# A change to a kernel

A Trainium2 kernel in Tile. Each change is traced through the code before it is run; then its result is given, and at the end why.

## The inputs

From the reference program:

~~~python
D_MODEL = 1024
BATCH = 1
SEQ = 2048
DEPTH = 1
GLA_HEADS = 4
GLA_DK = 64
GLA_DV = 128
GLA_QK_WIDTH = GLA_HEADS * GLA_DK
GLA_WIDTH = GLA_HEADS * GLA_DV
GATE_RANK = 16
GATE_NORMALIZER = 16.0
CHUNK = 64
CONV_WIDTH = D_MODEL // 2
CONV_GROUPS = 8
CONV_K = 3
MIX_WIDTH = GLA_WIDTH + CONV_WIDTH
D_FF = int(math.ceil(8 * D_MODEL / 3 / 256) * 256)
NORM_EPS = 1e-6
COL_Q = GLA_QK_WIDTH
COL_K = GLA_QK_WIDTH
COL_V = GLA_WIDTH
COL_G = GLA_WIDTH
COL_A = GATE_RANK
COL_CB = CONV_WIDTH
COL_CC = CONV_WIDTH
COL_CH = CONV_WIDTH
IN_COLS = COL_Q + COL_K + COL_V + COL_G + COL_A + COL_CB + COL_CC + COL_CH
kernel_name = "hymba_gla_shortconv_block"
_drawn_inputs = setup_inputs
def setup_inputs(seed: int = 0) -> dict:
    key = jax.random.key(seed)
    ks = jax.random.split(key, 16)
    f32 = jnp.float32
    n = lambda k, shape, scale: (jax.random.normal(k, shape, f32) * scale)
    return {
        "x": n(ks[0], (BATCH, SEQ, D_MODEL), 1.0),
        "norm1_g": 1.0 + n(ks[1], (DEPTH, D_MODEL), 0.02),
        "w_in": n(ks[2], (DEPTH, D_MODEL, IN_COLS), D_MODEL ** -0.5),
        "w_gate_up": n(ks[3], (DEPTH, GATE_RANK, GLA_QK_WIDTH), GATE_RANK ** -0.5),
        "b_gate": n(ks[4], (DEPTH, GLA_QK_WIDTH), 0.01),
        "gla_norm_g": 1.0 + n(ks[5], (DEPTH, GLA_DV), 0.02),
        "conv_w": n(ks[6], (DEPTH, CONV_K, CONV_WIDTH), CONV_K ** -0.5),
        "w_out": n(ks[7], (DEPTH, MIX_WIDTH, D_MODEL), MIX_WIDTH ** -0.5),
        "norm2_g": 1.0 + n(ks[8], (DEPTH, D_MODEL), 0.02),
        "w_ffn_gate": n(ks[9], (DEPTH, D_MODEL, D_FF), D_MODEL ** -0.5),
        "w_ffn_up": n(ks[10], (DEPTH, D_MODEL, D_FF), D_MODEL ** -0.5),
        "w_ffn_down": n(ks[11], (DEPTH, D_FF, D_MODEL), D_FF ** -0.5),
        "norm_f_g": 1.0 + n(ks[12], (D_MODEL,), 0.02),
    }
def setup_inputs(seed=0):
    import zlib
    import numpy as np
    out = dict(_drawn_inputs(seed))
    spreads = {}
    factors = {'b_gate': 8.0, 'gla_norm_g': 6.834, 'norm2_g': 4.98, 'norm_f_g': 2.887}
    for name, (base, spread) in spreads.items():
        noise = np.random.default_rng([zlib.crc32(name.encode()), seed]).standard_normal(out[name].shape)
        drawn = base * np.exp(spread * noise) if base else spread * noise
        out[name] = __import__('jax').numpy.asarray(drawn.astype(out[name].dtype))
    for name, factor in factors.items():
        out[name] = (out[name] * factor).astype(out[name].dtype)
    return out
~~~

## The kernel

This version passes the check below.

~~~python
from contextlib import ExitStack
from itertools import chain
import concourse.bass as bass
import concourse.tile as tile
from concourse import mybir
from concourse._compat import with_exitstack
from concourse.masks import make_identity
F32 = mybir.dt.float32
F32R = mybir.dt.float32r
U32 = mybir.dt.uint32
AF = mybir.ActivationFunctionType
ALU = mybir.AluOpType
PSUM = bass.MemoryType.PSUM
DRAM = bass.MemoryType.DRAM
P = 128
D = 1024
SEQ = 2048
PB = 512
NB = SEQ // PB
KD = D // P
PT = PB // P
HEADS = 4
DFF = 2816
NF = DFF // P
EPS = 1e-6
PRODUCTS = [
    ("A11", "B11"), ("S2", "T2"), ("S1", "T1"), ("S3", "T3"),
    ("A12", "B21"), ("A22", "T4"), ("S4", "B22"),
]
C_G1, C_G2, C_GF, C_BG, C_GN, C_CW = 0, 8, 16, 24, 26, 27
N_SMALL = 39
@with_exitstack
def tile_hymba_block(ctx, tc, x, xt, win, wa, wgu, wout, wffn, wdown, wdown_first, small, out):
    nc = tc.nc
    act, dve, pool, pe = nc.scalar, nc.vector, nc.gpsimd, nc.tensor
    def pool_of(name, bufs, **kw):
        return ctx.enter_context(tc.tile_pool(name=name, bufs=bufs, **kw))
    const = pool_of("const", 1)
    opp = pool_of("opp", 28)
    rawp = pool_of("rawp", 2)
    wqp = pool_of("wqp", 4)
    tp = pool_of("tp", 9)
    bx = pool_of("bx", 11)
    tiny = pool_of("tiny", 2)
    ps = pool_of("ps", 8, space=PSUM)
    dram = pool_of("dram", 1, space=DRAM)
    ident = const.tile([P, P], F32, name="ident")
    make_identity(nc, ident)
    ones = const.tile([P, P], F32, name="ones")
    dve.memset(ones[:], 1.0)
    mask = const.tile([P, 2, P], F32, name="mask")
    dve.memset(mask[:], 1.0)
    pool.affine_select(
        out=mask[:], in_=mask[:], compare_op=ALU.is_ge, fill=0.0, base=0,
        pattern=[[0, 2], [1, P]], channel_multiplier=-1,
    )
    one_t = ones[:, 0:1]
    sml = const.tile([P, N_SMALL], F32, name="sml")
    nc.sync.dma_start(sml[:], small)
    wgu_sb = const.tile([P, 256], F32, name="wgu_sb")
    wa_sb = const.tile([P, KD, 32], F32, name="wa_sb")
    scores = const.tile([P, HEADS, P], F32, name="scores")
    dve.memset(scores[:], 0.0)
    carry = const.tile([P, HEADS, P], F32, name="carry")
    dve.memset(carry[:], 0.0)
    state = [const.tile([P, P], F32, name=f"state{i}") for i in range(2)]
    halo = const.tile([P, 4, 2], F32, name="halo")
    dve.memset(halo[:], 0.0)
    def scratch(name, n):
        return [
            [dram.tile([P, PB], F32, name=f"{name}{b}_{i}") for i in range(n)] for b in range(NB)
        ]
    s_kq, s_d, s_v, s_g = scratch("sk", 4), scratch("sd", 2), scratch("sv", 4), scratch("sg", 4)
    s_mix, s_x1 = scratch("sm", 4), scratch("sx", KD)
    s_act = [
        [
            {n: dram.tile([P, PB], F32, name=f"sa{half}_{m}_{n}") for _, n in PRODUCTS}
            for m in range(NF // 2)
        ]
        for half in range(2)
    ]
    s_gla = [dram.tile([P, HEADS, PB], F32, name=f"sgla{b}") for b in range(NB)]
    s_rb = [dram.tile([P, PB], F32, name=f"srb{b}") for b in range(NB)]
    def col(c):
        return sml[:, c : c + 1]
    def bank(name="mm"):
        return ps.tile([P, PB], F32, name=name, tag="mm")
    def tt(name):
        return tp.tile([P, PB], F32, name=name, tag="t")
    def bt(name, shape=(P, PB)):
        return bx.tile(list(shape), F32, name=name, tag="b")
    def load(dst, src):
        return nc.sync.dma_start(dst, src)
    def store(dst, src):
        nc.scalar.dma_start(dst, src)
    last_hi = []
    def split(src, hi, lo):
        last_hi[:] = [act.activation(hi, src, AF.Copy)]
        return dve.tensor_tensor(lo, src, hi.bitcast(F32), ALU.subtract)
    def rsqrt(y, v, l, y0):
        act.activation(l, v, AF.Ln)
        act.activation(y0, l, AF.Exp, scale=-0.5)
        dve.tensor_tensor(l, y0, y0, ALU.mult)
        dve.scalar_tensor_tensor(l, l, -0.5, v, ALU.mult, ALU.mult)
        dve.scalar_tensor_tensor(y, l, 1.5, y0, ALU.add, ALU.mult)
    def column_rstd(ssq, n):
        tot = bank("tot")
        pe.matmul(tot[:], ones[:], ssq[:], start=True, stop=True)
        finish_rstd(ssq, tot, n)
        return ssq
    def finish_rstd(v, tot, n):
        l, y0 = bt("l"), bt("y0")
        dve.tensor_scalar(v[:], tot[:], 1.0 / n, EPS, ALU.mult, ALU.add)
        rsqrt(v[:], v[:], l[:], y0[:])
    background = []
    pace = [0]
    def step():
        while background:
            try:
                next(background[0])
                return
            except StopIteration:
                background.pop(0)
    def tick():
        pace[0] += 1
        if pace[0] % 2 == 0:
            step()
    def drain_background(until=lambda: False):
        while background and not until():
            step()
    def split_op(src):
        o = opp.tile([P, 2, PB], F32R, name="op", tag="op")
        split(src, o[:, 0, :], o[:, 1, :])
        return o
    def no_operands():
        return {b: [] for _, b in PRODUCTS}
    def build(quad, ops):
        def put(n, src):
            ops[n].append(split_op(src[:]))
        for k in range(4):
            b11 = quad(k, 0)
            put("B11", b11)
            b12 = quad(k, 1)
            t1 = bt("t1")
            pool.tensor_tensor(t1[:], b12[:], b11[:], ALU.subtract)
            put("T1", t1)
            b21 = quad(k + 4, 0)
            put("B21", b21)
            b22 = quad(k + 4, 1)
            pool.tensor_tensor(t1[:], b22[:], t1[:], ALU.subtract)
            put("T2", t1)
            pool.tensor_tensor(b12[:], b22[:], b12[:], ALU.subtract)
            put("T3", b12)
            pool.tensor_tensor(t1[:], t1[:], b21[:], ALU.subtract)
            put("T4", t1)
            put("B22", b22)
            yield
    def build_first(quad, w, later):
        ops = {b: [] for _, b in PRODUCTS}
        h, o = {}, {}
        quarters = ("A11", "A12"), ("A21", "A22")
        los = []
        for j in range(2):
            for r in range(2):
                o[r, j] = bank()
            for k in range(KD):
                with ExitStack() as stack:
                    if len(los) > 1:
                        stack.enter_context(tc.issue_after(los[-2].ins))
                    h[k, j] = quad(k, j)
                x = opp.tile([P, 2, PB], F32R, name="op", tag="op")
                los.append(split(h[k, j][:], x[:, 0, :], x[:, 1, :]))
                if (j, k) == (0, 3):
                    rbs[1] = column_rstd(later, D)
                name = ("B11", "B12")[j] if k < 4 else ("B21", "B22")[j]
                ops.setdefault(name, []).append(x)
                c = slice(k % 4 * P, (k % 4 + 1) * P)
                for r in range(2):
                    q = w[quarters[r][k // 4]]
                    pe.matmul(o[r, j][:], q[:, 0, c], x[:, 0, :], start=k == 0, stop=False)
                    pe.matmul(o[r, j][:], q[:, 0, c], x[:, 1, :], start=False, stop=False)
                    pe.matmul(o[r, j][:], q[:, 1, c], x[:, 0, :], start=False, stop=k == KD - 1)
        for k in range(4):
            t1 = bt("t1")
            b11, b12, b21, b22 = h[k, 0], h[k, 1], h[k + 4, 0], h[k + 4, 1]
            for n, y, a, b in (
                ("T1", t1, b12, b11), ("T2", t1, b22, t1), ("T3", b12, b22, b12), ("T4", t1, t1, b21)
            ):
                pool.tensor_tensor(y[:], a[:], b[:], ALU.subtract)
                ops[n].append(split_op(y[:]))
        return ops, [(r, j, o[r, j], True) for j in range(2) for r in range(2)]
    def weight_quarter(src):
        n = src.shape[-1]
        h = wqp.tile([P, 2, PB], F32R, name="wq", tag="wq")[:, :, 0:n]
        split(src, h[:, 0, :], h[:, 1, :])
        return h
    def raw_weights(src):
        n = src.shape[-1]
        raw = rawp.tile([P, 4 * PB], F32, name="raw", tag="raw")[:, 0 : 4 * n]
        raw = raw.rearrange("p (a n) -> p a n", a=4)
        load(raw, src)
        return raw
    def unit_weights(src):
        raw = raw_weights(src)
        n = src.shape[-1]
        a11, a12, a22, a21 = [raw[:, i, :] for i in range(4)]
        s1 = rawp.tile([P, PB], F32, name="s1", tag="s1", bufs=1)[:, 0:n]
        w = {"A11": weight_quarter(a11)}
        pool.tensor_tensor(s1, a21, a22, ALU.add)
        pool.tensor_tensor(a21, a11, a21, ALU.subtract)
        pool.tensor_tensor(a11, s1, a11, ALU.subtract)
        w["S2"] = weight_quarter(a11)
        w["S1"] = weight_quarter(s1)
        w["S3"] = weight_quarter(a21)
        w["A12"] = weight_quarter(a12)
        w["A22"] = weight_quarter(a22)
        pool.tensor_tensor(a12, a12, a11, ALU.subtract)
        w["S4"] = weight_quarter(a12)
        return w
    def product_step(o, w, op, k, first):
        n = len(op)
        c = slice(k * P, (k + 1) * P)
        wh, wl = w[:, 0, c], w[:, 1, c]
        xh, xl = op[k][:, 0, :], op[k][:, 1, :]
        pe.matmul(o[:], wh, xh, start=first and k == 0, stop=False, skip_group_check=True)
        pe.matmul(o[:], wh, xl, start=False, stop=False, skip_group_check=True)
        pe.matmul(o[:], wl, xh, start=False, stop=k == n - 1, skip_group_check=True)
    def unit(src, ops, wide=()):
        w = unit_weights(src)
        o = [None] * 7
        def mul(i, bank_of=None):
            if i in wide:
                return
            o[i] = bank() if bank_of is None else o[bank_of]
            n, m = PRODUCTS[i]
            for k in range(len(ops[m])):
                product_step(o[i], w[n], ops[m], k, bank_of is None)
            tick()
        for i in wide:
            o[i] = bank()
        for k in range(4 if wide else 0):
            for i in wide:
                n, m = PRODUCTS[i]
                product_step(o[i], w[n], ops[m], k, True)
            step()
        mul(0)
        p1 = tt("p1")
        act.activation(p1[:], o[0][:], AF.Copy)
        mul(1)
        u2 = tt("u2")
        dve.tensor_tensor(u2[:], o[1][:], p1[:], ALU.add)
        mul(2)
        if wide:
            mul(3)
            dve.tensor_tensor(p1[:], u2[:], o[3][:], ALU.add)
        else:
            mul(3, 1)
            dve.tensor_tensor(p1[:], o[1][:], p1[:], ALU.add)
        c22 = tt("c22")
        dve.tensor_tensor(c22[:], o[2][:], p1[:], ALU.add)
        if wide:
            dve.tensor_tensor(u2[:], u2[:], o[2][:], ALU.add)
            mul(4)
            c11 = tt("c11")
            act.activation(c11[:], o[0][:], AF.Copy)
            dve.tensor_tensor(c11[:], o[4][:], c11[:], ALU.add)
        else:
            mul(4, 0)
            c11 = o[0]
        mul(5)
        dve.tensor_tensor(p1[:], p1[:], o[5][:], ALU.subtract)
        mul(6, None if wide else 2)
        dve.tensor_tensor(u2[:], u2[:], o[6 if wide else 2][:], ALU.add)
        return [(0, 0, c11, not wide), (1, 1, c22, False), (1, 0, p1, False), (0, 1, u2, False)]
    def settled(c, in_psum):
        if not in_psum:
            return c
        s = tt("c11")
        act.activation(s[:], c[:], AF.Copy)
        return s
    def silu(c, in_psum):
        s = tt("sg") if in_psum else c
        act.activation(s[:], c[:], AF.Silu)
        return s
    rbs = {}
    def row_stats(b):
        ssq = tiny.tile([P, PT, 2], F32, name="ssq", tag="ssq")
        for t in range(PT):
            for e in range(2):
                xn = bt("xn")
                r0 = b * PB + t * P
                load(xn[:], x[r0 : r0 + P, e * PB : (e + 1) * PB])
                act.activation(xn[:], xn[:], AF.Square, accum_out=ssq[:, t, e : e + 1])
            yield
        v, l, y0 = [tiny.tile([P, PT], F32, name=n, tag=n) for n in ("msq", "rl", "ry")]
        dve.tensor_tensor(v[:], ssq[:, :, 0], ssq[:, :, 1], ALU.add)
        dve.tensor_scalar(v[:], v[:], 1.0 / D, EPS, ALU.mult, ALU.add)
        rsqrt(v[:], v[:], l[:], y0[:])
        rb_ps = bank("rb_ps")
        for t in range(PT):
            rep = tiny.tile([P, P], F32, name="rep", tag="rep")
            dve.tensor_copy(rep[:], v[:, t : t + 1].to_broadcast([P, P]))
            pe.transpose(rb_ps[:, t * P : (t + 1) * P], rep[:], ident[:])
        rb = bt("rb2")
        act.activation(rb[:], rb_ps[:], AF.Copy)
        store(s_rb[b][:], rb[:])
    raws, first_weights, last_load = {}, {}, []
    def first_stats():
        for j in range(2):
            for k in range(KD):
                h = bt("h") if j else tt("h")
                raws[j, k] = h
                last_load[:] = [load(h[:], xt[j, :, k, :])]
            if j == 0:
                raw = raw_weights(win[0])
        ssq = [tiny.tile([P, PB], F32, name="rb2", tag="rb") for _ in range(2)]
        for j in range(2):
            for k in range(KD):
                if k == 0:
                    act.activation(ssq[j][:], raws[j, k][:], AF.Square)
                else:
                    q = opp.tile([P, 2, PB], F32, name="q", tag="op")
                    act.activation(q[:, 0, :], raws[j, k][:], AF.Square)
                    add = pool if j else dve
                    add.tensor_tensor(ssq[j][:], ssq[j][:], q[:, 0, :], ALU.add)
            if j == 0:
                rbs[0] = column_rstd(ssq[0], D)
                for n, i in (("A11", 0), ("A21", 3), ("A12", 1), ("A22", 2)):
                    first_weights[n] = weight_quarter(raw[:, i, :])
        return ssq[1]
    def scaled(src, g, rb, h=None):
        if h is None:
            h = bt("h")
            load(h[:], src)
        dve.scalar_tensor_tensor(h[:], h[:], g, rb[:], ALU.mult, ALU.mult)
        return h
    def build_h(half, later):
        a = [bank("a_ps") for _ in range(2)]
        for j in range(2):
            b = 2 * half + j
            if half:
                rbs[b] = tiny.tile([P, PB], F32, name="rb2", tag="rb")
                load(rbs[b][:], s_rb[b][:])
        def quad(k, j):
            h = scaled(
                xt[2 * half + j, :, k, :], col(C_G1 + k), rbs[2 * half + j],
                raws.get((2 * half + j, k)),
            )
            p0 = 32 * (k % 4)
            pe.matmul(
                a[j][p0 : p0 + 32, :], wa_sb[:, k, :], h[:], start=k < 4, stop=k >= 4,
                tile_position=(0, p0), skip_group_check=True,
            )
            return h
        first = None
        if half == 0:
            ops, first = build_first(quad, first_weights, later)
        else:
            ops = no_operands()
            for _ in build(quad, ops):
                pass
        a_sb = [bt("a_sb") for _ in range(2)]
        for j in range(2):
            act.activation(a_sb[j][:], a[j][:], AF.Copy)
            background.append(forget_gate(2 * half + j, a_sb[j]))
        return ops, first
    def forget_gate(b, a_sb):
        em, dn, el = [
            tiny.tile([P, 2, PT], F32, name=n, tag=n, bufs=4) for n in ("em", "dn", "el")
        ]
        for i in range(2):
            z = bank("z")
            pe.matmul(z[:], wgu_sb[:, i * P : (i + 1) * P], a_sb[:], start=True, stop=True)
            bg = col(C_BG + i)
            t1, t2 = bt("g1"), bt("g2")
            act.activation(t1[:], z[:], AF.Abs, bias=bg)
            dve.tensor_scalar(t2[:], z[:], bg, 0.0, ALU.add, ALU.min)
            act.activation(t1[:], t1[:], AF.Exp, scale=-1.0)
            act.activation(t1[:], t1[:], AF.Ln, bias=one_t)
            dve.tensor_tensor(t2[:], t2[:], t1[:], ALU.subtract)
            for t in range(PT):
                s = slice(t * P, (t + 1) * P)
                dve.tensor_tensor_scan(t1[:, s], ones[:], t2[:, s], 0.0, ALU.mult, ALU.add)
            bs = t1.rearrange("p (a b) -> p a b", b=P)
            dd = t2.rearrange("p (a b) -> p a b", b=P)
            act.activation(em[:, i, :], bs[:, :, 63], AF.Exp, scale=1.0 / 16.0)
            dve.tensor_tensor(dd, bs, bs[:, :, 63:64].to_broadcast([P, PT, P]), ALU.subtract)
            act.activation(el[:, i, :], dd[:, :, P - 1], AF.Exp, scale=1.0 / 16.0)
            dve.tensor_tensor(dn[:, i, :], em[:, i, :], el[:, i, :], ALU.mult)
            store(s_d[b][i][:], t2[:])
            yield
        decays[b] = em, dn, el
    def in_proj(half, ops, first):
        def units():
            for u in range(12):
                with ExitStack() as stack:
                    if half == 0 and u == 1:
                        stack.enter_context(tc.issue_after(last_load[0].ins))
                    yield first if u == 0 and first else unit(win[u], ops)
        units = units()
        for dst, i0 in ((s_kq, 0), (s_kq, 2), (s_v, 0), (s_v, 2)):
            for r, j, c, p in next(units):
                store(dst[2 * half + j][i0 + r][:], settled(c, p)[:])
        for i0 in (0, 2):
            for r, j, c, p in next(units):
                store(s_g[2 * half + j][i0 + r][:], silu(c, p)[:])
        background.append(gla_half(half))
        for i0 in (0, 2):
            cc = {(r, j): settled(c, p) for r, j, c, p in next(units)}
            ch = {(r, j): c for r, j, c, _ in next(units)}
            for r in range(2):
                i = i0 + r
                for j in range(2):
                    s = tp.tile([P, PB + 2], F32, name="u", tag="t")
                    dve.tensor_tensor(s[:, 2:], ch[r, j][:], cc[r, j][:], ALU.mult)
                    dve.tensor_copy(s[:, 0:2], halo[:, i, :])
                    dve.tensor_copy(halo[:, i, :], s[:, PB : PB + 2])
                    y = cc[r, j]
                    dve.tensor_scalar(y[:], s[:, 0:PB], col(C_CW + i), None, ALU.mult)
                    for n in (1, 2):
                        dve.scalar_tensor_tensor(
                            y[:], s[:, n : n + PB], col(C_CW + 4 * n + i), y[:], ALU.mult, ALU.add
                        )
            for r, j, c, _ in next(units):
                y = cc[r, j]
                dve.tensor_tensor(y[:], c[:], y[:], ALU.mult)
                store(s_mix[2 * half + j][i0 + r][:], y[:])
    def gla_half(half):
        chunks = [(b, t) for b in (2 * half, 2 * half + 1) for t in range(PT)]
        nxt = gla_load(*chunks[0])
        for n, (b, t) in enumerate(chunks):
            cur = nxt
            s = gla_scores(b, t, *cur)
            yield
            if n + 1 < len(chunks):
                nxt = gla_load(*chunks[n + 1])
            o = gla_outputs(b, t, *s)
            yield
            gla_finish(b, t, *o)
            done.add((b, t))
            yield
    decays = {}
    done = set()
    def gla_load(b, t):
        s = slice(t * P, (t + 1) * P)
        kq, e, vt, g = [bt(n, (P, 4, P)) for n in ("kq", "ee", "vt", "gt")]
        for dst, src in ((kq, s_kq[b]), (e[:, 2:4, :], s_d[b]), (vt, s_v[b]), (g, s_g[b])):
            for i, r in enumerate(src):
                load(dst[:, i, :], r[:, s])
        act.activation(e[:, 0:2, :], e[:, 2:4, :], AF.Exp, scale=-1.0 / 16.0)
        act.activation(e[:, 2:4, :], e[:, 2:4, :], AF.Exp, scale=1.0 / 16.0)
        dve.tensor_tensor(kq[:, 0:2, :], kq[:, 0:2, :], e[:, 0:2, :], ALU.mult)
        dve.scalar_tensor_tensor(
            kq[:, 2:4, :], kq[:, 2:4, :], 0.125, e[:, 2:4, :], ALU.mult, ALU.mult
        )
        return kq, e, vt, g
    def gla_scores(b, t, kq, kt, v, g):
        sc = [ps.tile([P, 2, P], F32, name="sc", tag="mm") for _ in range(2)]
        for i in range(2):
            for e in range(2):
                r = slice(64 * e, 64 * e + 64)
                pe.matmul(sc[e][:, i, :], kq[r, i, :], kq[r, 2 + i, :], start=True, stop=True)
        smv = scores.rearrange("p (i e) c -> p e i c", e=2)
        for e in range(2):
            dve.copy_predicated(smv[:, e], mask[:].bitcast(U32), sc[e][:])
        kt_ps = ps.tile([P, 2, P], F32, name="kt_ps", tag="mm")
        for i in range(2):
            pe.transpose(kt_ps[:, i, :], kq[:, i, :], ident[:])
        v_ps = ps.tile([P, HEADS, P], F32, name="v_ps", tag="mm")
        for h in range(HEADS):
            pe.transpose(v_ps[:, h, :], v[:, h, :], ident[:])
        act.activation(kt[:, 0:2, :], kt_ps[:], AF.Copy)
        act.activation(v[:], v_ps[:], AF.Copy)
        if b or t:
            em = decays[b][0]
            for h in range(HEADS):
                i, r = h // 2, slice(64 * (h % 2), 64 * (h % 2) + 64)
                act.activation(carry[r, h, :], state[i][r, :], AF.Copy, scale=em[r, i, t : t + 1])
        return kq, kt, v, g
    def gla_outputs(b, t, kq, kt, v, g):
        first = b == 0 and t == 0
        _, dn, el = decays[b]
        o = ps.tile([P, HEADS, P], F32, name="o_ps", tag="mm")
        for h in range(HEADS):
            pe.matmul(o[:, h, :], v[:, h, :], scores[:, h, :], start=True, stop=first)
            if not first:
                pe.matmul(o[:, h, :], carry[:, h, :], kq[:, 2 + h // 2, :], start=False, stop=True)
        if b < NB - 1 or t < PT - 1:
            kv = ps.tile([P, 2, P], F32, name="kv", tag="mm")
            for i in range(2):
                for e in range(2):
                    pe.matmul(
                        kv[64 * e : 64 * e + 64, i, :], kt[:, i, 64 * e : 64 * e + 64],
                        v[:, 2 * i + e, :], start=True, stop=True,
                    )
            for i in range(2):
                last = el[:, i, t : t + 1]
                if first:
                    dve.tensor_scalar(state[i][:], kv[:, i, :], last, None, ALU.mult)
                else:
                    kvs = tiny.tile([P, P], F32, name="kvs", tag="kvs")
                    dve.tensor_scalar(kvs[:], kv[:, i, :], last, None, ALU.mult)
                    dve.scalar_tensor_tensor(
                        state[i][:], state[i][:], dn[:, i, t : t + 1], kvs[:], ALU.mult, ALU.add
                    )
        o2 = o.rearrange("p h c -> p (h c)")
        osb, sq = bt("osb"), bt("sq")
        act.activation(osb[:], o2, AF.Copy)
        act.activation(sq[:], o2, AF.Square)
        return osb, sq, g
    def gla_finish(b, t, osb, sq, g):
        rs = column_rstd(sq, P)
        dve.scalar_tensor_tensor(osb[:], osb[:], col(C_GN), rs[:], ALU.mult, ALU.mult)
        ov = osb.rearrange("p (h c) -> p h c", c=P)
        dve.tensor_tensor(ov, ov, g[:], ALU.mult)
        store(s_gla[b][:, :, t * P : (t + 1) * P], ov)
    def plain_weights(src, n):
        raw = rawp.tile([P, 4, PB], F32, name="raw", tag="raw")
        load(raw[:, 0:n, :], src)
        for i in range(n):
            h = weight_quarter(raw[:, i, :])
            for k in range(4):
                yield h[:, 0, k * P : (k + 1) * P], h[:, 1, k * P : (k + 1) * P]
    def sum_squares(ssq, y, first):
        if first:
            act.activation(ssq[:], y, AF.Square)
        else:
            q = tt("q")
            act.activation(q[:], y, AF.Square)
            pool.tensor_tensor(ssq[:], ssq[:], q[:], ALU.add)
    def build_mix(half):
        ops = []
        for k in range(KD):
            pair = []
            for j in range(2):
                b = 2 * half + j
                m = bt("m")
                load(m[:], s_gla[b][:, k, :] if k < HEADS else s_mix[b][k - HEADS][:])
                pair.append(split_op(m[:]))
            ops.append(pair)
        return ops
    def rb_later(ssq, b):
        yield
        rb = column_rstd(ssq, D)
        store(s_rb[b][:], rb[:])
        yield
    def out_proj(half, ops):
        ssq = [tiny.tile([P, PB], F32, name=f"ssx{j}", tag=f"ssx{j}", bufs=1) for j in range(2)]
        ws = chain.from_iterable(plain_weights(wout[u], 4) for u in range(4))
        for d0 in range(0, KD, 2):
            o = {(e, j): bank() for e in range(2) for j in range(2)}
            for k in range(KD):
                for e in range(2):
                    wh, wl = next(ws)
                    for j in range(2):
                        m = ops[k][j]
                        pe.matmul(o[e, j][:], wh, m[:, 0, :], start=k == 0, stop=False)
                        pe.matmul(o[e, j][:], wh, m[:, 1, :], start=False, stop=False)
                    for j in range(2):
                        pe.matmul(
                            o[e, j][:], wl, ops[k][j][:, 0, :], start=False, stop=k == KD - 1
                        )
                tick()
            for e in range(2):
                for j in range(2):
                    b, dt = 2 * half + j, d0 + e
                    y = tt("y")
                    load(y[:], xt[b, :, dt, :])
                    dve.tensor_tensor(y[:], y[:], o[e, j][:], ALU.add)
                    store(s_x1[b][dt][:], y[:])
                    sum_squares(ssq[j], y[:], dt == 0)
        for j in range(2):
            background.append(rb_later(ssq[j], 2 * half + j))
    def build_h2(half):
        rb = []
        for j in range(2):
            r = tiny.tile([P, PB], F32, name="rb2", tag="rb")
            load(r[:], s_rb[2 * half + j][:])
            rb.append(r)
        ops = no_operands()
        steps = build(lambda k, j: scaled(s_x1[2 * half + j][k][:], col(C_G2 + k), rb[j]), ops)
        for k, _ in enumerate(steps):
            if k == 2:
                drain_background()
        return ops
    def ffn_up(half, ops):
        for m in range(NF // 2):
            us = unit(wffn[2 * m], ops, range(7) if m == 0 else ())
            sg = {(r, j): silu(c, p) for r, j, c, p in us}
            for r, j, c, _ in unit(wffn[2 * m + 1], ops):
                s = sg[r, j]
                dve.tensor_tensor(s[:], c[:], s[:], ALU.mult)
            b11, b12, b21, b22 = [sg[r, j] for r in range(2) for j in range(2)]
            t1, t2, t3, t4 = [bt(n) for n in ("t1", "t2", "t3", "t4")]
            dst = s_act[half][m]
            for n, y in (("B11", b11), ("B21", b21), ("B22", b22)):
                store(dst[n][:], y[:])
            for y, p, q in ((t1, b12, b11), (t2, b22, t1), (t3, b22, b12), (t4, t2, b21)):
                pool.tensor_tensor(y[:], p[:], q[:], ALU.subtract)
            background.append(store_later(dst, zip(("T1", "T2", "T3", "T4"), (t1, t2, t3, t4))))
    def store_later(dst, values):
        for n, y in values:
            yield
            with tc.issue_after(last_hi[0].ins):
                store(dst[n][:], y[:])
    def build_act(half, ms):
        ops = {n: [] for _, n in PRODUCTS}
        for _, n in PRODUCTS:
            for m in ms:
                a = bt("av")
                load(a[:], s_act[half][m][n][:])
                ops[n].append(split_op(a[:]))
        return ops
    def ffn_down(half):
        ssq = [tiny.tile([P, PB], F32, name=f"ssx{j}", tag=f"ssx{j}", bufs=1) for j in range(2)]
        y = {}
        for u, m0 in enumerate((0, 2, 5, 8)):
            ms = range(m0, m0 + (3 if u else 2))
            last = u == 3
            if last:
                drain_background()
            ops = build_act(half, ms)
            if u == 0:
                for d in range(KD):
                    pair = opp.tile([P, 2, PB], F32, name="y", tag="op") if d < KD - 1 else None
                    for j in range(2):
                        y[d, j] = bt("y")[:] if pair is None else pair[:, j, :]
                        load(y[d, j], s_x1[2 * half + j][d][:])
            for d0 in range(0, KD, 2):
                src = wdown[4 * u - 4 + d0 // 2] if u else wdown_first[d0 // 2]
                for r, j, c, p in unit(src, ops):
                    yy = y[d0 + r, j]
                    (pool if (r, j) == (1, 1) else dve).tensor_tensor(yy, c[:], yy, ALU.add)
                    if last:
                        sum_squares(ssq[j], yy, d0 == 0 and r == j)
        def finish():
            yield
            rb = [column_rstd(ssq[j], D) for j in range(2)]
            yield
            for d in range(KD):
                for j in range(2):
                    yy = y[d, j]
                    dve.scalar_tensor_tensor(yy, yy, col(C_GF + d), rb[j][:], ALU.mult, ALU.mult)
                    store(out[2 * half + j, :, d, :], yy)
        background.append(finish())
    act.preload_act_table_set("natural_log_exp_and_others")
    later = first_stats()
    load(wa_sb[:], wa)
    load(wgu_sb[:], wgu)
    for half in range(2):
        ops, first = build_h(half, later)
        if half == 0:
            background.extend([row_stats(2), row_stats(3)])
        in_proj(half, ops, first)
    for half in range(2):
        drain_background(lambda: (2 * half + 1, PT - 1) in done)
        out_proj(half, build_mix(half))
    for half in range(2):
        ffn_up(half, build_h2(half))
        ffn_down(half)
    drain_background()
_INS = ["x", "xt", "win", "wa", "wgu", "wout", "wffn", "wdown", "wdown_first", "small"]
_OUTS = [((NB, P, KD, PB), "float32")]
def _layout(i):
    import numpy as np
    c = np.ascontiguousarray
    x = np.asarray(i["x"])[0]
    w = np.asarray(i["w_in"])[0]
    q, k, v, g, a = 0, 256, 512, 1024, 1536
    cb, cc, ch = 1552, 2064, 2576
    def tiles(m, c0):
        return m[:, c0 : c0 + P].reshape(-1, P, P)
    def unit(m, c0, c1):
        t0, t1 = tiles(m, c0), tiles(m, c1)
        quads = [t0[:4], t0[4:], t1[4:], t1[:4]]
        return np.stack(quads).transpose(2, 0, 1, 3).reshape(P, 4, PB)
    win = [unit(w, s, s + P) for s in (k, q, v, v + 256, g, g + 256)]
    for i0 in (0, 256):
        win += [unit(w, s + i0, s + i0 + P) for s in (cc, ch, cb)]
    wa = np.zeros((P, KD, 32), w.dtype)
    wa[:, :, :16] = w[:, a : a + 16].reshape(KD, P, 16).transpose(1, 0, 2)
    wgu = np.zeros((4, 32, 256), w.dtype)
    wgu[:, :16] = np.asarray(i["w_gate_up"])[0]
    wg, wu = np.asarray(i["w_ffn_gate"])[0], np.asarray(i["w_ffn_up"])[0]
    ff = []
    for m in range(NF // 2):
        ff += [unit(s, 2 * m * P, (2 * m + 1) * P) for s in (wg, wu)]
    def stream(m, n, group):
        t = np.stack([tiles(m, d * P) for d in range(KD)])
        t = t.reshape(KD // group, group, -1, P, P).transpose(0, 2, 1, 3, 4).reshape(n, 16, P, P)
        return t.transpose(0, 2, 1, 3).reshape(n, P, 4, PB)
    wd = np.asarray(i["w_ffn_down"])[0]
    def down(m0, n):
        us = []
        for d0 in range(0, KD, 2):
            t0, t1 = [tiles(wd, (d0 + e) * P)[2 * m0 : 2 * (m0 + n)] for e in range(2)]
            us.append(np.stack([t0[0::2], t0[1::2], t1[1::2], t1[0::2]]))
        return np.stack(us).transpose(0, 3, 1, 2, 4).reshape(-1, P, 4, n * P)
    small = np.concatenate(
        [
            np.asarray(i["norm1_g"])[0].reshape(8, P),
            np.asarray(i["norm2_g"])[0].reshape(8, P),
            np.asarray(i["norm_f_g"]).reshape(8, P),
            np.asarray(i["b_gate"])[0].reshape(2, P),
            np.asarray(i["gla_norm_g"])[0].reshape(1, P),
            np.asarray(i["conv_w"])[0].reshape(12, P),
        ]
    ).T
    return {
        "x": c(x),
        "xt": c(x.reshape(NB, PB, KD, P).transpose(0, 3, 2, 1)),
        "win": c(np.stack(win)),
        "wa": wa,
        "wgu": wgu.reshape(P, 256),
        "wout": c(stream(np.asarray(i["w_out"])[0], 4, 2)),
        "wffn": c(np.stack(ff)),
        "wdown": c(np.concatenate([down(m0, 3) for m0 in (2, 5, 8)])),
        "wdown_first": c(down(0, 2)),
        "small": c(small),
    }
def kernel(**inputs):
    import numpy as _np
    import concourse.bacc as _bacc
    import concourse.tile as _tile
    from concourse import mybir as _mybir
    from concourse.bass_utils import run_bass_kernel_spmd as _run
    nc = _bacc.Bacc("TRN2", target_bir_lowering=False, num_devices=1)
    given = _layout(inputs)
    arrays, args = {}, []
    for name in _INS:
        a = given[name]
        arrays[f"in_{name}_dram"] = a
        args.append(
            nc.dram_tensor(
                f"in_{name}_dram", a.shape, _mybir.dt.from_np(a.dtype), kind="ExternalInput"
            ).ap()
        )
    for i, (shape, dtype) in enumerate(_OUTS):
        dt = _mybir.dt.from_np(_np.dtype(dtype))
        args.append(nc.dram_tensor(f"out_{i}_dram", shape, dt, kind="ExternalOutput").ap())
    with _tile.TileContext(nc, schedule_with_timeline_sim=True) as tc:
        tile_hymba_block(tc, *args)
    r = _run(nc, [arrays], core_ids=[0])
    o = r.results[0]["out_0_dram"]
    return o.transpose(0, 3, 2, 1).reshape(1, SEQ, D)
~~~

## The check

Each version is built for the chip and then run in the instruction-level simulator with its race detector on. The run must end, and the outputs must be finite and agree with the reference within bounds. A version can fail by a data race, a semaphore race, a deadlock, NaN or inf, wrong values, a read of memory that it has not written, or a refusal by the build. The simulator fills memory that was never written with NaN and refuses most reads of bytes that still belong to an earlier tile. Tile gives a tile its slot at its first write; tiles of one tag take their slots in the order in which the code first writes them, while other ready work may be reordered; a deadlock over slots is found when the kernel is built.

## Change 1, to the kernel above

~~~diff
--- before.py
+++ after.py
@@ -22,6 +22,8 @@
 HEADS = 4
 DFF = 2816
 NF = DFF // P
+GROUPS = (0, 2, 5, 8)
+LAST_GROUP = GROUPS[-1]
 EPS = 1e-6
 PRODUCTS = [
     ("A11", "B11"), ("S2", "T2"), ("S1", "T1"), ("S3", "T3"),
@@ -74,7 +76,10 @@
     s_mix, s_x1 = scratch("sm", 4), scratch("sx", KD)
     s_act = [
         [
-            {n: dram.tile([P, PB], F32, name=f"sa{half}_{m}_{n}") for _, n in PRODUCTS}
+            {
+                n: dram.tile([P, PB], F32, name=f"sa{half}_{m}_{n}")
+                for n in ("B11", "B12", "B21", "B22", "T1", "T2", "T3", "T4")
+            }
             for m in range(NF // 2)
         ]
         for half in range(2)
@@ -137,24 +142,25 @@
     def build(quad, ops):
         def put(n, src):
             ops[n].append(split_op(src[:]))
+        t1, b12 = [], []
         for k in range(4):
-            b11 = quad(k, 0)
-            put("B11", b11)
-            b12 = quad(k, 1)
-            t1 = bt("t1")
-            pool.tensor_tensor(t1[:], b12[:], b11[:], ALU.subtract)
-            put("T1", t1)
+            t1.append(quad(k, 0))
+            put("B11", t1[k])
+        for k in range(4):
+            b12.append(quad(k, 1))
+            pool.tensor_tensor(t1[k][:], b12[k][:], t1[k][:], ALU.subtract)
+            put("T1", t1[k])
+        for k in range(4):
+            b22 = quad(k + 4, 1)
+            pool.tensor_tensor(t1[k][:], b22[:], t1[k][:], ALU.subtract)
+            put("T2", t1[k])
+            pool.tensor_tensor(b12[k][:], b22[:], b12[k][:], ALU.subtract)
+            put("T3", b12[k])
             b21 = quad(k + 4, 0)
             put("B21", b21)
-            b22 = quad(k + 4, 1)
-            pool.tensor_tensor(t1[:], b22[:], t1[:], ALU.subtract)
-            put("T2", t1)
-            pool.tensor_tensor(b12[:], b22[:], b12[:], ALU.subtract)
-            put("T3", b12)
-            pool.tensor_tensor(t1[:], t1[:], b21[:], ALU.subtract)
-            put("T4", t1)
+            pool.tensor_tensor(t1[k][:], t1[k][:], b21[:], ALU.subtract)
+            put("T4", t1[k])
             put("B22", b22)
-            yield
     def build_first(quad, w, later):
         ops = {b: [] for _, b in PRODUCTS}
         h, o = {}, {}
@@ -357,8 +363,7 @@
             ops, first = build_first(quad, first_weights, later)
         else:
             ops = no_operands()
-            for _ in build(quad, ops):
-                pass
+            build(quad, ops)
         a_sb = [bt("a_sb") for _ in range(2)]
         for j in range(2):
             act.activation(a_sb[j][:], a[j][:], AF.Copy)
@@ -540,7 +545,8 @@
             ops.append(pair)
         return ops
     def rb_later(ssq, b):
-        yield
+        for _ in range(4):
+            yield
         rb = column_rstd(ssq, D)
         store(s_rb[b][:], rb[:])
         yield
@@ -578,10 +584,7 @@
             load(r[:], s_rb[2 * half + j][:])
             rb.append(r)
         ops = no_operands()
-        steps = build(lambda k, j: scaled(s_x1[2 * half + j][k][:], col(C_G2 + k), rb[j]), ops)
-        for k, _ in enumerate(steps):
-            if k == 2:
-                drain_background()
+        build(lambda k, j: scaled(s_x1[2 * half + j][k][:], col(C_G2 + k), rb[j]), ops)
         return ops
     def ffn_up(half, ops):
         for m in range(NF // 2):
@@ -593,56 +596,105 @@
             b11, b12, b21, b22 = [sg[r, j] for r in range(2) for j in range(2)]
             t1, t2, t3, t4 = [bt(n) for n in ("t1", "t2", "t3", "t4")]
             dst = s_act[half][m]
-            for n, y in (("B11", b11), ("B21", b21), ("B22", b22)):
-                store(dst[n][:], y[:])
+            for n, y in (("B11", b11), ("B21", b21), ("B22", b22), ("B12", b12)):
+                if n != "B12" or half == 1 and m >= LAST_GROUP:
+                    store(dst[n][:], y[:])
             for y, p, q in ((t1, b12, b11), (t2, b22, t1), (t3, b22, b12), (t4, t2, b21)):
                 pool.tensor_tensor(y[:], p[:], q[:], ALU.subtract)
-            background.append(store_later(dst, zip(("T1", "T2", "T3", "T4"), (t1, t2, t3, t4))))
+            background.insert(0, store_later(dst, zip(("T1", "T2", "T3", "T4"), (t1, t2, t3, t4))))
     def store_later(dst, values):
         for n, y in values:
             yield
             with tc.issue_after(last_hi[0].ins):
                 store(dst[n][:], y[:])
-    def build_act(half, ms):
-        ops = {n: [] for _, n in PRODUCTS}
-        for _, n in PRODUCTS:
-            for m in ms:
-                a = bt("av")
-                load(a[:], s_act[half][m][n][:])
-                ops[n].append(split_op(a[:]))
-        return ops
+    def act_op(half, m, n):
+        a = bt("av")
+        load(a[:], s_act[half][m][n][:])
+        return split_op(a[:])
     def ffn_down(half):
-        ssq = [tiny.tile([P, PB], F32, name=f"ssx{j}", tag=f"ssx{j}", bufs=1) for j in range(2)]
         y = {}
-        for u, m0 in enumerate((0, 2, 5, 8)):
+        for u, m0 in enumerate(GROUPS):
             ms = range(m0, m0 + (3 if u else 2))
-            last = u == 3
+            last = m0 == LAST_GROUP
             if last:
                 drain_background()
-            ops = build_act(half, ms)
+            ops = {n: [act_op(half, m, n) for m in ms] for _, n in PRODUCTS}
             if u == 0:
                 for d in range(KD):
                     pair = opp.tile([P, 2, PB], F32, name="y", tag="op") if d < KD - 1 else None
                     for j in range(2):
                         y[d, j] = bt("y")[:] if pair is None else pair[:, j, :]
                         load(y[d, j], s_x1[2 * half + j][d][:])
+            if last and half:
+                ssq = [
+                    tiny.tile([P, PB], F32, name=f"ssx{j}", tag=f"ssx{j}", bufs=1) for j in range(2)
+                ]
             for d0 in range(0, KD, 2):
                 src = wdown[4 * u - 4 + d0 // 2] if u else wdown_first[d0 // 2]
+                if last and half and d0 == KD - 2:
+                    last_unit(src, ops, [act_op(half, m, "B12") for m in ms], y, ssq)
+                    break
                 for r, j, c, p in unit(src, ops):
                     yy = y[d0 + r, j]
-                    (pool if (r, j) == (1, 1) else dve).tensor_tensor(yy, c[:], yy, ALU.add)
-                    if last:
+                    eng = dve if p or last and half and r != j else pool
+                    eng.tensor_tensor(yy, c[:], yy, ALU.add)
+                    if last and half:
                         sum_squares(ssq[j], yy, d0 == 0 and r == j)
-        def finish():
+                    elif last:
+                        store(s_x1[2 * half + j][d0 + r][:], yy)
+        if half == 0:
+            background.append(finish_later(half))
+    def finish_later(half):
+        for j in range(2):
+            ssq = tiny.tile([P, PB], F32, name="ssx0", tag="ssx0", bufs=1)
+            for d in range(KD):
+                y = bt("y")
+                load(y[:], s_x1[2 * half + j][d][:])
+                yield
+                sum_squares(ssq, y[:], d == 0)
             yield
-            rb = [column_rstd(ssq[j], D) for j in range(2)]
-            yield
+            rb = column_rstd(ssq, D)
             for d in range(KD):
-                for j in range(2):
-                    yy = y[d, j]
-                    dve.scalar_tensor_tensor(yy, yy, col(C_GF + d), rb[j][:], ALU.mult, ALU.mult)
-                    store(out[2 * half + j, :, d, :], yy)
-        background.append(finish())
+                y = bt("y")
+                load(y[:], s_x1[2 * half + j][d][:])
+                yield
+                dve.scalar_tensor_tensor(y[:], y[:], col(C_GF + d), rb[:], ALU.mult, ALU.mult)
+                store(out[2 * half + j, :, d, :], y[:])
+    def last_unit(src, ops, b12, y, ssq):
+        raw = raw_weights(src)
+        w = [weight_quarter(raw[:, i, :]) for i in range(4)]
+        rows = ((w[0], w[1]), (w[3], w[2]))
+        columns = (ops["B11"], ops["B21"]), (b12, ops["B22"])
+        act.preload_act_table_set("natural_log_exp_and_others")
+        tots = []
+        for j in range(2):
+            qs = [ssq[j]]
+            for r in range(2):
+                o = bank()
+                for i in range(2):
+                    for k in range(len(b12)):
+                        product_step(o, rows[r][i], columns[j][i], k, i == 0)
+                yy = y[KD - 2 + r, j]
+                dve.tensor_tensor(yy, o[:], yy, ALU.add)
+                q = tt("q")
+                act.activation(q[:], yy, AF.Square)
+                qs.append(q)
+            tots.append(qs)
+        for j, qs in enumerate(tots):
+            tot = bank("tot")
+            for i, q in enumerate(qs):
+                pe.matmul(tot[:], ones[:], q[:], start=i == 0, stop=i == len(qs) - 1)
+            finish_rstd(qs[0], tot, D)
+            for d in range(KD):
+                yy = y[d, j]
+                if d % 3 == 2:
+                    act.activation(yy, yy, AF.Copy, scale=col(C_GF + d))
+                    pool.tensor_tensor(yy, yy, qs[0][:], ALU.mult)
+                else:
+                    dve.scalar_tensor_tensor(
+                        yy, yy, col(C_GF + d), qs[0][:], ALU.mult, ALU.mult
+                    )
+                load(out[2 + j, :, d, :], yy)
     act.preload_act_table_set("natural_log_exp_and_others")
     later = first_stats()
     load(wa_sb[:], wa)
~~~

### Trace

1. The diff, hunk by hunk.
- `GROUPS` and `LAST_GROUP = 8` are constants.
- `s_act` gains a DRAM tile `B12`, making eight names per `m`.
- `build` becomes three plain loops of four trips. It keeps lists `t1` and `b12` of tag "b" (pool `bx`, 11 slots) and has no `yield`.
- `build_h` and `build_h2` call it directly, and the `drain_background()` inside `build_h2` goes.
- `rb_later` yields four times before its work.
- `ffn_up` stores `B12` for half 1, m >= 8, and inserts `store_later` at the front of `background`.
- `ffn_down`: `act_op` replaces `build_act`; half 0 spills y to `s_x1` and appends `finish_later`; half 1 ends in `last_unit`.

2. New `build`, tag "b" lifetimes. Each `quad` through `scaled` writes one fresh `bt("h")` in half 1, because `raws` holds only keys for blocks 0 and 1.
- Loop 1 writes t1[0..3]. Each is read again in loop 2 and loop 3, so none is released: 4 slots.
- Loop 2 writes b12[0..3]. Each is read in loop 3 by `pool.tensor_tensor(b12[k][:], b22[:], b12[k][:], ALU.subtract)`: 8 slots.
- Loop 3, k=0, writes b22 (9) and b21 (10). Only after this trip do t1[0] and b12[0] go.
So the peak is 10 of 11, and nothing of the first eight can go before b22 exists. The old code peaked at 4: b12, t1, b21, b22.

3. Is any "b" tile held by suspended background work when `build_h(1)` runs? Count the ticks of half 0. Unit 0 is `first`, with no tick. Units 1 to 11 make 7 ticks each, 77 in all. `tick` steps on even values.
- Units 1 to 5 are ticks 1..35, giving 17 steps. Background then holds two `forget_gate` (2 yields each) and two `row_stats` (4 yields each), 12 steps. The 13th ends `row_stats(3)` and the list is empty.
- `background.append(gla_half(half))` follows unit 5. Units 6 to 11 are ticks 36..77, with even values 36..76: 21 steps.
- `gla_half(0)` has 8 chunks of 3 yields, 24. After 21 it is suspended just past `gla_finish` of chunk 6 (b=1, t=2).
During chunk 6, `nxt = gla_load(*chunks[n + 1])` has written kq, e, vt and g of chunk 7 (b=1, t=3). These are four "b" tiles, first written in code before `build_h(1)`. Chunk 6's osb, sq, l and y0 are finished with.

4. Slots: 4 held + 8 for t1 and b12 = 12, against 11. t1[0..3] and b12[0..2] fill the pool, and b12[3] must wait for one of chunk 7's tiles. The old build needed 4 + 4 = 8, and fitted.

5. Does that alone deadlock? No: later ready work may be reordered, so chunk 7's remaining readers could be scheduled ahead of the blocked load. Which readers must run to free a slot?
- kq: last read by `pe.matmul(o[:, h, :], carry[:, h, :], kq[:, 2 + h // 2, :], ...)` in `gla_outputs`.
- kt (the e tile): read by the `kv` matmuls there, since b=1 < NB-1.
- v: read by `pe.matmul(o[:, h, :], v[:, h, :], ...)` there.
- g: read in `gla_finish`, later still.
So every one of the four needs `gla_outputs(1, 3)` or later. `gla_scores` alone frees none.

6. Can `gla_outputs(1, 3)` run before b12[3]? It writes `o = ps.tile(... name="o_ps", tag="mm")`. Tag "mm" also serves every `bank()`, and tiles of one tag are first written in code order. Follow half 1's first ticks.
- Unit 0: `mul(0)` writes a bank from B11, then tick 78 is even. That is step 22: `gla_scores(1, 3)` writes sc, kt_ps and v_ps.
- `mul(1)` writes a bank from product ("S2", "T2"). Tick 79 makes no step.
- `mul(2)` writes a bank from ("S1", "T1"). Tick 80 is step 23: `gla_outputs(1, 3)`.
Therefore o_ps and kv come after `mul(1)`'s bank in the first-write order.

7. `mul(1)`'s first write is `product_step(..., k=0)` with `ops["T2"][0]`. That operand is split from t1[0] after `pool.tensor_tensor(t1[k][:], b22[:], t1[k][:], ALU.subtract)`, so it needs b22 of k=0. b22 is the ninth "b" tile of `build`, whose first write follows b12[3]'s in tag order.
The cycle: b12[3] waits for a slot of kq, e, vt or g; those wait for `gla_outputs(1, 3)`; its o_ps and kv wait behind `mul(1)`'s bank; that bank waits for T2[0]; T2[0] waits for b22; b22 waits behind b12[3].

8. Could another release break it? t1[0..3] all wait for T2 and so for b22. b12[0..2] wait for T3, also b22. That is 7 build tiles and 4 chunk tiles, the whole pool. A further free PSUM bank does not help, since the order of first writes binds and not only the count. The removed `yield` is not a way out: the old `build_h` loop only passed over it. The cycle closes on every schedule.

9. A second possible point: `a_ps` for j=1 is first written by `quad(0, 1)`, which fits in the seven granted slots. `mul(0)` needs only B11, also reachable. The blockage stands at b12[3], not earlier.

10. Remaining places, briefly.
- `build_h2(0)`: the `rb_later` of blocks 0 and 1 take 5 steps each, and `out_proj(1)` makes 32 ticks, 16 steps. At most two leftover GLA steps go ahead, since `drain_background(until)` stops once (3, 3) is done. `s_rb[0]` and `s_rb[1]` are stored in time. `s_rb[2]` and `s_rb[3]` are stored before `ffn_down(0)`'s last group.
- `build_h2(1)`: `finish_later` was appended but not started, so it holds no "b" tile. 10 of 11 fits.
- `B12` is stored for half 1, m = 8, 9, 10, exactly the range that `last_unit` reads.
- `s_x1` is rewritten for half 0 after y was loaded from it, and `finish_later` reads it later in code, which Tile tracks as a DRAM tile.
- `eng = dve if p or ...` keeps GpSimd from a PSUM c11 (the Trainium skill's PSUM page: GpSimd cannot touch PSUM). The other results of `unit` are "t" tiles in SBUF.
- `last_unit` holds three "t" tiles per column at most, and its rows pair w[0], w[1] and w[3], w[2] match the order a11, a12, a22, a21.
None of these comes before step 7.

11. Weighing: the one fault found is the slot cycle between tag "b" (11 slots) and the first-write order of tag "mm", in `build_h(1)`. It rests on 21 of 24 GLA steps having run and on eight tiles held by the new loops. It needs no particular timing, and it should be met when the kernel is built. The forecast is a deadlock.

Verdict before the run: it deadlocks (chance of passing: 4 in 100).

### Result

The version deadlocked.

~~~text
DeadlockException: Deadlock detected!
Tile raw_3589 (needed by I-3590, InstDMACopy from kernel.py::98) is waiting for a slot of tag 'raw' (without tag= or offset=, a tile's tag is its name) of pool 'rawp' (bufs=2); all of that tag's slots are held by raw_3190, raw_3401.
Tile h_3074 (needed by I-3075, InstDMACopy from kernel.py::98) is waiting for a slot of tag 'b' of pool 'bx' (bufs=11); all of that tag's slots are held by ee_2908, gt_2910, h_3022, h_3029, h_3036, h_3043, h_3050, h_3058, h_3066, kq_2907, vt_2909.
Tile wq_3211 (needed by I-3212, InstActivation from kernel.py::103) is waiting for a slot of tag 'wq' (without tag= or offset=, a tile's tag is its name) of pool 'wqp' (bufs=4); all of that tag's slots are held by wq_3199, wq_3202, wq_3205, wq_3208.
If the tiles on a line above must be live at the same time, raise bufs= for their tag or give some of them another tag.
  line 793, in kernel: with _tile.TileContext(nc, schedule_with_timeline_sim=True) as tc:
~~~

## Trying a fix

Steps 4 to 7 found this fault. `h_3074` is the fourth `b12`; seven `h` tiles and chunk (1, 3)'s `kq_2907`, `ee_2908`, `vt_2909`, `gt_2910` fill the 11 slots. A repair must finish that chunk before the eight long-lived tiles are written; the new `build` stays.

~~~diff
--- before.py
+++ after.py
@@ -364,4 +364,5 @@
         else:
             ops = no_operands()
+            drain_background()
             build(quad, ops)
         a_sb = [bt("a_sb") for _ in range(2)]
~~~

The drain emits the last three steps of `gla_half(0)` before any `h` of half 1, so `build` starts with no "b" tile held and peaks at 10 of 11. Later step counts are unchanged, as those steps came before an idle stretch. The main risk is hidden: with four yields in `rb_later`, half 1's `ssx0` is first written in code before half 0's is read. At most six of nine "t" tiles wait there, so it should resolve. Chance of passing: 82 in 100.

The patched version passed the check.

The run confirms that finishing chunk (1, 3) first removes the slot cycle; the patched version was not run on a chip. It cures the fault. The forecast's "peaks at 10 of 11" is false: the peak is 9. The cause's "must finish that chunk" is too strong: by the same count, completing each `k` before the next in the build that `build_h(1)` runs would also do, with 4 tiles beside the chunk's 4. Given up is the place of the last three GLA steps among unit 0's products in the code; they now stand before half 1's `build`.

## Why change 1 failed

The deciding rule comes from the check's text: a slot is given at first write, and tiles of one tag are first written in code order. Reordering of ready work therefore cannot carry the suspended chunk past an earlier "mm" first write.

Before the change, each trip of `build` used up its own tiles. Its 4 beside the chunk's 4 made 8 of 11.

On a chip. The build stops while the instructions are being ordered, so no program exists and nothing reaches a chip.

The trace in hindsight. The forecast was right. Steps 3 to 7 decided it: 21 of 24 GLA steps, four chunk tiles, `b12[3]` blocked, and the order of "mm" first writes.

Step 2 is false in "Only after this trip do t1[0] and b12[0] go": `b12[0]` is last read by `put("T3", b12[k])`, before `quad(k + 4, 0)`. The demand is therefore 9, not 10. Step 10's "10 of 11 fits" inherits this. It does not change the cause.

The patched version bears out step 10's finding that `build_h2` fits, since the long loops run there unchanged. Step 10's bound of three "t" tiles per column in `last_unit` is loose: `qs` holds two, and its first entry `ssq[j]` is a tile of pool `tiny`.

To carry over. When a loop is reordered so that more tiles of one tag stay live, add the tiles that a suspended background generator already holds at each call site. If the sum exceeds the slots, check whether releasing those tiles needs a first write that waits for the blocked tile, either directly or because it stands, in the order of its own tag, behind a first write that depends on the blocked tile.
